# A change to a kernel

A Trainium2 kernel in raw Bass. Each change is traced through the code before it is run; then its result is given, and at the end why.

## The inputs

From the reference program:

~~~python
D_MODEL = 1024
BATCH = 1
SEQ = 512
DEPTH = 1
N_HEADS = 8
HEAD_DIM = 64
V_DIM = 2 * HEAD_DIM
QK_WIDTH = N_HEADS * 2 * HEAD_DIM
ATTN_WIDTH = N_HEADS * V_DIM
Q_BLOCK = 128
SSM_WIDTH = D_MODEL // 2
SSM_GROUP = 16
SSM_GROUPS = SSM_WIDTH // SSM_GROUP
SSM_STATE = 64
DT_MIN = 1e-3
DT_MAX = 1e-1
D_FF = 4 * D_MODEL
N_BUCKETS = 32
MAX_DISTANCE = 128
EPS = 1e-6
IN_WIDTH = 2 * QK_WIDTH + ATTN_WIDTH + SSM_WIDTH + 2 * D_MODEL
SPLITS = [QK_WIDTH, 2 * QK_WIDTH, 2 * QK_WIDTH + ATTN_WIDTH,
          2 * QK_WIDTH + ATTN_WIDTH + SSM_WIDTH,
          2 * QK_WIDTH + ATTN_WIDTH + SSM_WIDTH + D_MODEL]
kernel_name = 'hybrid_diffattn_s5_gated_block'
~~~

The reference program's inputs, by name, type and shape:

~~~text
x: float32 [1, 512, 1024]
g_mix: float32 [1, 1024]
w_in: float32 [1, 1024, 5632]
lambda_q1: float32 [1, 64]
lambda_k1: float32 [1, 64]
lambda_q2: float32 [1, 64]
lambda_k2: float32 [1, 64]
subln_g: float32 [1, 128]
rel_bias: float32 [32, 8]
ssm_a_re: float32 [1, 32, 64]
ssm_a_im: float32 [1, 32, 64]
ssm_log_dt: float32 [1, 32]
ssm_b_re: float32 [1, 32, 64, 16]
ssm_b_im: float32 [1, 32, 64, 16]
ssm_c_re: float32 [1, 32, 16, 64]
ssm_c_im: float32 [1, 32, 16, 64]
ssm_d: float32 [1, 512]
w_glu: float32 [1, 512, 2048]
w_out: float32 [1, 1024, 1024]
g_mlp: float32 [1, 1024]
w1: float32 [1, 1024, 4096]
w2: float32 [1, 4096, 1024]
g_final: float32 [1024]
~~~

## The kernel

This version passes the check below. Parts that the changes do not touch are left out, as marked.

~~~python
import math
from contextlib import ExitStack
import numpy as np
import concourse.bass as bass
from concourse import mybir
from concourse.alu_op_type import AluOpType as ALU
ACT = mybir.ActivationFunctionType
F32 = mybir.dt.float32
F32R = mybir.dt.float32r
P = 128
SEQ, D_MODEL = 512, 1024
N_HEADS, HEAD_DIM, V_DIM = 8, 64, 128
SSM_WIDTH, SSM_GROUP, SSM_GROUPS, SSM_STATE = 512, 16, 32, 64
D_FF = 4096
N_BUCKETS, MAX_DISTANCE = 32, 128
EPS = 1e-6
LAM_INIT = 0.8 - 0.6 * math.exp(-0.3 * 0)
MASKED = -1e30
TOK = SEQ // P
KT = D_MODEL // P
UT = SSM_WIDTH // P
PAIRS = SSM_GROUPS // 2
HALF = SEQ // 2
BIAS_W = 640
BLOCKS = N_HEADS * TOK
RING = 4
U_SSM, U_V, U_GA, U_QK, U_GS, U_GLU, U_OUT, U_MLP = 0, 4, 12, 20, 36, 44, 52, 60
N_UNITS = U_MLP + 64
COL_Q, COL_K, COL_V, COL_U, COL_GA, COL_GS = 0, 1024, 2048, 3072, 3584, 4608
B_SCORE, B_WT, B_O, B_QK, B_Y, B_BU, B_T = 0, 2, 3, 4, 5, 6, 4
# ... lines 31 to 38 left out
def build(nc, x, g_mix, w_in, lambda_q1, lambda_k1, lambda_q2, lambda_k2, subln_g, rel_bias,
# ... lines 40 to 43 left out
    at = {"next": base}
    def sb(name, shape, dt=F32, offset=None):
        size = 4 * int(np.prod(shape[1:]))
        if offset is None:
            offset = at["next"]
            at["next"] += (size + 31) // 32 * 32
        at[name] = offset
        return nc.alloc_sbuf_tensor_at(name, list(shape), dt, offset=offset)
    def sem(name):
        return ctx.enter_context(nc.semaphore(name))
    ident = sb("ident", [P, P])
    hT_hi = sb("hT_hi", [P, KT, SEQ], F32R)
    hT_lo = sb("hT_lo", [P, KT, SEQ], F32R)
# ... lines 57 to 59 left out
    mixA = sb("mixA", [P, TOK, D_MODEL])
    V = sb("V", [P, TOK, D_MODEL])
    uT = sb("uT", [P, UT, SEQ])
    E_re = sb("E_re", [P, PAIRS, HALF])
    BT = sb("BT", [P, 2, 2, UT, P])
    CT = sb("CT", [P, PAIRS, 2, 2, 32])
    E_im = sb("E_im", [P, PAIRS, HALF])
    rt = sb("rt", [P, 4, SEQ])
    st = sb("st", [P, 2, SEQ])
    qT = sb("qT", [P, 2, SEQ])
    kT = sb("kT", [P, 2, SEQ])
    bias = sb("bias", [P, 2, SEQ])
    Pm = sb("Pm", [P, 2, 2, SEQ])
    wT = sb("wT", [P, 2, SEQ])
    mag = sb("mag", [P, 5, PAIRS])
    coef = sb("coef", [P, 2, 2, PAIRS])
    pw = sb("pw", [P, 2, 2, PAIRS])
    pwt = sb("pwt", [P, 4, PAIRS])
    cols = sb("cols", [P, 2 * KT + UT])
# ... lines 79 to 86 stand in the diff
    rinv = sb("rinv", [P, 8, 2])
    cfac = sb("cfac", [P, 2, 1])
    nlam = sb("nlam", [P, 4])
    osq = sb("osq", [P, V_DIM])
    eps_t = sb("eps_t", [P, 1])
    halfpi = sb("halfpi", [P, 1])
    assert at["next"] <= nc.sbuf_usable_end, (at["next"], nc.sbuf_usable_end)
    pt = at["qT"]
    prm = sb("prm", [PAIRS, 20, P], offset=pt)
    b_nat = sb("b_nat", [P, 2, PAIRS, SSM_GROUP], offset=pt + 10240)
    c_nat = sb("c_nat", [P, 2, UT, 2, SSM_STATE], offset=pt + 12288)
    c_pk = sb("c_pk", [P, 2, PAIRS, SSM_GROUP], offset=pt + 16384)
    oneh = sb("oneh", [N_BUCKETS, BIAS_W], offset=pt + 18432)
    frow = sb("frow", [N_HEADS, BIAS_W], offset=pt + 20992)
    lamv = sb("lamv", [P, 2, 2, HEAD_DIM], offset=at["rt"] + 11264)
    cols_nat = sb("cols_nat", [2 * KT + UT, P], offset=pt + 23552)
    bb = sb("bb", [P, 2, PAIRS, 32], offset=at["rt"])
    bt = sb("bt", [P, 4, PAIRS, SSM_GROUP], offset=at["rt"] + 4096)
    rb = sb("rb", [N_BUCKETS, N_HEADS], offset=at["rt"] + 8192)
# ... lines 106 to 134 stand in the diff
    gates_done = sem("gates_done"); zt_used = sem("zt_used")
    cols_turned = sem("cols_turned"); cols_copied = sem("cols_copied")
    prep = sem("prep"); lam_dots = sem("lam_dots"); args_ready = sem("args_ready"); prm_ready = sem("prm_ready"); prm_copied = sem("prm_copied"); prep_act = sem("prep_act"); prm_turned = sem("prm_turned")
    table = sem("table"); bb_ready = sem("bb_ready"); bb_turned = sem("bb_turned")
    BT_ready = sem("BT_ready"); c_turned = sem("c_turned"); c_packed = sem("c_packed")
    bu_ready = sem("bu_ready"); bu_read = sem("bu_read"); ssm_step = sem("ssm_step")
    y_ready = sem("y_ready"); y_done = sem("y_done"); gelu_done = sem("gelu_done")
    gT_hi_done = sem("gT_hi_done"); gT_lo_done = sem("gT_lo_done")
    qk_copied = sem("qk_copied")
    score_ready = sem("score_ready"); score_read = sem("score_read"); nmax_ready = sem("nmax_ready")
    exp_done = sem("exp_done"); att_step = sem("att_step"); wT_ready = sem("wT_ready")
    wT_copied = sem("wT_copied"); pv_done = sem("pv_done"); o_squared = sem("o_squared")
    o_gated = sem("o_gated"); rsub_step = sem("rsub_step"); mixed_done = sem("mixed_done")
    f_relu = sem("f_relu"); f_hi_done = sem("f_hi_done")
    f_sq = sem("f_sq"); f_lo_done = sem("f_lo_done"); out_ready = sem("out_ready")
    NAT_OUT, NAT_END = 2 * TOK, 12 * TOK
# ... lines 151 to 155 left out
    def unit_source(u):
# ... lines 157 to 164 left out
        if u < U_GLU:
            return row_unit(w_in, 256 * ((u - U_GS) % 4), COL_GS + 512 * ((u - U_GS) // 4))
        if u < U_OUT:
            c = (u - U_GLU) // 2
            return row_unit(w_glu, 256 * ((u - U_GLU) % 2), (1 - c % 2) * D_MODEL + 512 * (c // 2))
        if u < U_MLP:
            return row_unit(w_out, 256 * ((u - U_OUT) % 4), 512 * ((u - U_OUT) // 4))
        kind, quarter = MLP_ORDER[(u - U_MLP) // 8]
        n = (u - U_MLP) % 8
        if kind == "up":
            return col_unit(w1, 1024 * quarter + P * n)
        return row_unit(w2, 1024 * quarter + 256 * (n % 4), 512 * (n // 4))
    MLP_ORDER = [("up", 0), ("up", 1), ("down", 0), ("up", 2), ("down", 1), ("up", 3), ("down", 2), ("down", 3)]
    def last_unit(c):
# ... lines 179 to 184 left out
        if c < 10:
            return U_GLU + 2 * (c - 6) + 1
        if c < 12:
            return U_OUT + 4 * (c - 10) + 3
        step = MLP_ORDER.index(("down", (c - 12) // 2))
        return U_MLP + 8 * step + 4 * ((c - 12) % 2) + 3
    def wait_rows(eng, c, t):
        if t < TOK - 1:
            eng.wait_ge(nat_ready, (TOK - 1) * c + t + 1)
        else:
            eng.wait_ge(unit_used, last_unit(c) + 1)
# ... lines 196 to 202 stand in the diff
            dst = raw[:, u % RING, :]
            src = unit_source(u)
            sp.dma_start(dst.rearrange("p (k n) -> p k n", k=src.shape[1]), src).then_inc(raw_in[u % RING], 16)
        def load_bias(h):
            if h >= 2:
                sp.wait_ge(score_read, 2 * TOK * (h - 1))
            else:
                sp.wait_ge(BT_ready, 4)
                sp.wait_ge(c_packed, 4)
                sp.wait_ge(table, 1)
                sp.wait_ge(frow_done, 16)
            src = bass.AP(frow_dram.tensor, h * P * BIAS_W + P - 1, [[BIAS_W - 1, P], [1, SEQ]])
            sp.dma_start(bias[:, h % 2, :], src).then_inc(bias_in[h % 2], 16)
        for u in range(N_UNITS):
# ... lines 217 to 219 left out
                load_bias(1)
            if U_QK + 6 <= u < U_QK + 6 + 2 * (N_HEADS - 2) and u % 2 == 0:
                load_bias((u - U_QK - 6) // 2 + 2)
            if u == U_OUT:
# ... lines 224 to 236 stand in the diff
        nc.gpsimd.memset(eps_t[:, :], EPS).then_inc(tiles_set, 1)
        nc.gpsimd.memset(halfpi[:, :], math.pi / 2).then_inc(tiles_set, 1)
        pool.wait_ge(ident_set, 1)
        nc.gpsimd.affine_select(out=ident[:, :], in_=ident[:, :], compare_op=ALU.not_equal, fill=1.0,
                                base=0, pattern=[[-1, P]], channel_multiplier=1).then_inc(ident_set, 1)
        nc.gpsimd.memset(bb[:, :, :, :], 0.0).then_inc(tiles_set, 1)
        nc.gpsimd.memset(CT[:, :, :, :, :], 0.0).then_inc(tiles_set, 1)
        nc.gpsimd.memset(E_re[:, :, 0:1], 1.0).then_inc(tiles_set, 1)
        nc.gpsimd.memset(E_im[:, :, 0:1], 0.0).then_inc(tiles_set, 1)
        for u in range(N_UNITS):
            pool.wait_ge(w_hi_done, u + 1)
            nc.gpsimd.tensor_tensor(w_lo[:, u % RING, :], raw[:, u % RING, :],
                                    w_hi[:, u % RING, :].bitcast(F32), ALU.subtract).then_inc(w_lo_done, 1)
    @block.scalar
# ... lines 251 to 263 stand in the diff
                         (bass.AP(lambda_k2.tensor, 0, [[0, P], [1, HEAD_DIM]]), lamv[:, 1, 1, :]),
                         (rel_bias, rb[:, :]), (onehot, oneh[:, :]),
                         (ssm_b_re[0].rearrange("(i two) s h -> (two s) i h", two=2), b_nat[:, 0, :, :]),
                         (ssm_b_im[0].rearrange("(i two) s h -> (two s) i h", two=2), b_nat[:, 1, :, :]),
# ... lines 268 to 271 left out
            act.dma_start(dst, src).then_inc(consts_in, 16)
        def split_hi(u):
            if u >= N_UNITS:
                return
            act.wait_ge(raw_in[u % RING], 16 * (u // RING + 1))
# ... lines 277 to 319 stand in the diff
            act.wait_ge(unit_used, U_SSM + u + 1)
            nc.scalar.activation(uT[:, u, :], ps[:, u, :], ACT.Identity).then_inc(u_copied, 1)
        def copy_c():
            for ri in range(2):
                act.wait_ge(c_turned, ri + 1)
                for g2 in range(2):
                    rows = slice(64 * g2, 64 * g2 + 64)
                    src = ps[rows, 4 + ri, :].rearrange("p (t j g h) -> p (t j) g h", t=UT, g=2, h=SSM_GROUP)
                    nc.scalar.activation(c_pk[rows, ri, :, :], src[:, :, g2, :], ACT.Identity).then_inc(c_packed, 1)
        def copy_bb(half):
            for n in (2 * half, 2 * half + 1):
                act.wait_ge(bb_turned, n + 1)
                nc.scalar.activation(BT[:, n // 2, n % 2, :, :].rearrange("p t s -> p (t s)"),
                                     ps[:, 6 + n % 2, :], ACT.Identity).then_inc(BT_ready, 1)
        for u in range(U_V, U_QK):
            split_hi(u + 2)
# ... lines 336 to 341 left out
            if last:
                for t in range(TOK):
                    wait_rows(act, c, t)
                    if c < 2:
                        nc.scalar.activation(V[:, t, 512 * c:512 * c + 512], ps[:, t, :],
                                             ACT.Identity).then_inc(nat_copied, 1)
                    else:
                        if c == 2:
                            act.wait_ge(table, 1)
                        nc.scalar.activation(mixA[:, t, 512 * (c - 2):512 * (c - 1)], ps[:, t, :], ACT.Tanh,
                                             scale=0.5).then_inc(nat_copied, 1)
        def copy_qk(v):
# ... lines 354 to 360 left out
            dst = (qT, kT)[v % 2][:, h % 2, :]
            nc.scalar.activation(dst, ps[:, B_QK, :], ACT.Identity,
                                 scale=(HEAD_DIM ** -0.5 if v % 2 == 0 else 1.0)).then_inc(qk_copied, 1)
        def exps(n):
            L = P * (n % TOK + 1)
            act.wait_ge(nmax_ready, n + 1)
            for m in range(2):
                nc.scalar.activation(Pm[:, n % 2, m, 0:L], Pm[:, n % 2, m, 0:L], ACT.Exp,
                                     bias=nmx[:, n % 2, m:m + 1],
                                     accum_out=sums[:, n % 2, m:m + 1]).then_inc(exp_done, 1)
        def copy_wT(n):
# ... lines 372 to 375 left out
            nc.scalar.activation(wT[:, n % 2, 0:L], ps[:, B_WT, 0:L], ACT.Identity).then_inc(wT_copied, 1)
        def square_o(h):
            act.wait_ge(pv_done, TOK * (h + 1))
            for i in range(TOK):
# ... lines 380 to 382 left out
                nc.scalar.activation(osq[:, :], ps[:, B_O, P * i:P * i + P], ACT.Square,
                                     scale=rinv[:, n % 8, 0:1],
                                     accum_out=ssq[:, i, h:h + 1]).then_inc(o_squared, 1)
        for v in range(2):
            split_hi(U_QK + v + 2)
            copy_qk(v)
        for n in range(BLOCKS + 2):
            h, i = n // TOK, n % TOK
            if n < BLOCKS:
                exps(n)
                if i % 2 == 0 and h < N_HEADS - 1:
                    split_hi(U_QK + 2 * (h + 1) + i // 2 + 2)
            if 1 <= n <= BLOCKS:
                copy_wT(n - 1)
            if i % 2 == 1 and h < N_HEADS - 1:
# ... lines 398 to 400 left out
        for u in range(U_GS, U_GLU):
            split_hi(u + 2)
            c = 4 + (u - U_GS) // 4
            if (u - U_GS) % 4 == 3:
                for t in range(TOK):
                    wait_rows(act, c, t)
                    nc.scalar.activation(mixS[:, t, 512 * (c - 4):512 * (c - 3)], ps[:, t, :], ACT.Tanh,
                                         scale=0.5).then_inc(nat_copied, 1)
        act.wait_ge(o_squared, BLOCKS)
        nc.scalar.activation(ssq[:, :, :], ssq[:, :, :], ACT.Sqrt, bias=eps_t[:, :],
                             scale=1.0 / V_DIM).then_inc(rsub_step, 1)
        for k in range(UT):
            act.wait_ge(y_done, k + 1)
            nc.scalar.activation(uT[:, k, :], uT[:, k, :], ACT.Gelu_apprx_tanh).then_inc(gelu_done, 1)
        for k in range(UT):
            act.wait_ge(gelu_done, k + 1)
            nc.scalar.activation(gT_hi[:, k, :], uT[:, k, :], ACT.Identity).then_inc(gT_hi_done, 1)
# ... lines 418 to 423 stand in the diff
                    wait_rows(act, c, t)
# ... lines 425 to 442 stand in the diff
                u = U_MLP + 8 * step + n
                split_hi(u + 2)
                if kind == "up":
                    act.wait_ge(unit_used, u + 1)
# ... lines 447 to 449 left out
                    nc.scalar.activation(fr[:, f % 2, :], ps[:, B_T + f % 4, :], ACT.Relu).then_inc(f_relu, 1)
                    act.wait_ge(f_relu, f + 1)
                    if quarter >= 2 and n == 0:
                        act.wait_ge(unit_used, U_MLP + 8 * (MLP_ORDER.index(("down", quarter - 2)) + 1))
# ... lines 454 to 465 stand in the diff
        def link(ins):
            steps[0] += 1
            ins.then_inc(prep, 1)
        def settle():
            dve.wait_ge(prep, steps[0])
        TT, TS, STT = nc.vector.tensor_tensor, nc.vector.tensor_scalar, nc.vector.scalar_tensor_tensor
        def turn_lo(g, k, gain):
            dve.wait_ge(hT_hi_done, KT * g + k + 1)
            src, hi = ps[:, B_T + k % 4, :], hT_hi[:, k, :].bitcast(F32)
            if gain is None:
                ins = TT(hT_lo[:, k, :], src, hi, ALU.subtract)
            else:
# ... lines 478 to 507 stand in the diff
        link(TS(nlam[:, 0:1], nlam[:, 0:1], -LAM_INIT, None, ALU.add))
        def prow(i):
            return prm[:, i, :]
        A_RE, A_IM, A_DT, TH, MAG, COS, SIN, TURNS, RED, ABS, LR, LI, DEN, T0, T1, CR, CI = range(17)
        dt_b = dtt[:, 1, :].unsqueeze(2).to_broadcast([PAIRS, 2, SSM_STATE])
# ... lines 513 to 516 left out
        settle()
# ... lines 518 to 521 left out
        link(TS(prow(TURNS), prow(TH), 1.0 / (2 * math.pi), BIG, ALU.mult, ALU.add))
        settle()
        link(TS(prow(TURNS), prow(TURNS), -BIG, None, ALU.add))
        settle()
        link(STT(out=prow(RED), in0=prow(TURNS), scalar=-C1, in1=prow(TH), op0=ALU.mult, op1=ALU.add))
        settle()
        link(STT(out=prow(RED), in0=prow(TURNS), scalar=-C2, in1=prow(RED), op0=ALU.mult, op1=ALU.add))
        settle()
        link(STT(out=prow(RED), in0=prow(TURNS), scalar=-C3, in1=prow(RED), op0=ALU.mult, op1=ALU.add))
        settle()
        TS(prow(RED), prow(RED), 3.1415925, -3.1415925, ALU.min, ALU.max).then_inc(args_ready, 1)
        dve.wait_ge(args_ready, 2)
        STT(out=prow(ABS), in0=prow(RED), scalar=-1.0, in1=prow(RED), op0=ALU.mult,
# ... lines 535 to 537 left out
        settle()
        link(TT(prow(DEN), prow(T0), prow(T1), ALU.add))
        settle()
        link(nc.vector.reciprocal(prow(DEN), prow(DEN)))
        dve.wait_ge(prep_act, 5)
# ... lines 543 to 560 left out
        nc.vector.sem_inc(prm_ready, 1)
        dve.wait_ge(prm_turned, 1)
        nc.vector.tensor_copy(mag[:, :, :].rearrange("p a i -> p (a i)"), ps[:, 7, 0:5 * PAIRS]).then_inc(prm_copied, 1)
        dve.wait_ge(prm_copied, 1)
        def coef_b(half):
# ... lines 566 to 569 left out
            else:
                dve.wait_ge(tiles_set, 3)
# ... lines 572 to 576 left out
            for ri in range(2):
                for g2 in range(2):
                    rows, cols = slice(64 * g2, 64 * g2 + 64), slice(16 * g2, 16 * g2 + 16)
                    TT(bb[rows, ri, :, cols], bt[rows, 2 * ri, :, :], bt[rows, 2 * ri + 1, :, :],
                       (ALU.subtract, ALU.add)[ri]).then_inc(bb_ready, 1)
# ... lines 582 to 585 left out
        dve.wait_ge(tiles_set, 6)
        dve.wait_ge(turned, KT)
# ... lines 588 to 630 left out
        for g2 in range(2):
            rows, cols = slice(64 * g2, 64 * g2 + 64), slice(16 * g2, 16 * g2 + 16)
# ... lines 633 to 638 left out
        nc.vector.sem_inc(table, 1)
# ... lines 640 to 642 left out
        def ssm_part(i, part):
# ... lines 644 to 657 left out
            elif part == 1:
                done(2)
                TT(t[0], t[0], t[1], ALU.add).then_inc(ssm_step, 1)
# ... lines 661 to 663 left out
                for k in range(2):
                    done(5 + k)
                    nc.vector.tensor_tensor_scan(rt[:, 2 * k + 1, :], decay, rt[:, 2 * k, :], 0.0,
                                                 ALU.mult, ALU.add).then_inc(ssm_step, 1)
# ... lines 668 to 676 left out
            else:
# ... lines 678 to 680 left out
                TT(s[1], s[1], t[3], ALU.add).then_inc(ssm_step, 1)
        def y_skip(ut):
            dve.wait_ge(y_ready, 4 * ut + 4)
            STT(out=uT[:, ut, :], in0=uT[:, ut, :], scalar=d_col[:, ut:ut + 1], in1=ps[:, B_Y, :],
                op0=ALU.mult, op1=ALU.add).then_inc(y_done, 1)
# ... lines 686 to 690 left out
        def gate_a(c):
            for t in range(TOK):
                dve.wait_ge(nat_copied, TOK * (2 + c) + t + 1)
                g = mixA[:, t, 512 * c:512 * c + 512].rearrange("p (h v) -> p h v", v=V_DIM)
                STT(out=g, in0=g, scalar=1.0, in1=gsub[:, :].unsqueeze(1).to_broadcast([P, 4, V_DIM]),
                    op0=ALU.add, op1=ALU.mult).then_inc(gates_done, 1)
# ... lines 697 to 700 left out
        def pre(n):
# ... lines 702 to 707 left out
            for m in range(2):
                nc.vector.tensor_tensor_reduce(
                    out=Pm[:, n % 2, m, 0:L], in0=ps[:, B_SCORE + m, 0:L],
                    in1=bias[:, h % 2, SEQ - L:SEQ], scale=1.0, scalar=-3e38,
                    op0=ALU.add, op1=ALU.max, accum_out=mx[:, n % 2, m:m + 1]).then_inc(score_read, 1)
            dve.wait_ge(score_read, 2 * n + 2)
            TS(nmx[:, n % 2, :], mx[:, n % 2, :], -1.0, None, ALU.mult).then_inc(nmax_ready, 1)
        def post(n):
            L = P * (n % TOK + 1)
            dve.wait_ge(exp_done, 2 * n + 2)
            nc.vector.reciprocal(rinv[:, n % 8, :], sums[:, n % 2, :]).then_inc(att_step, 1)
# ... lines 719 to 722 left out
            STT(out=Pm[:, n % 2, 0, 0:L], in0=Pm[:, n % 2, 1, 0:L], scalar=cfac[:, n % 2, :],
                in1=Pm[:, n % 2, 0, 0:L], op0=ALU.mult, op1=ALU.add).then_inc(att_step, 1)
        def gate_o(h):
            dve.wait_ge(o_squared, TOK * (h + 1))
            for i in range(TOK):
                n = TOK * h + i
                g = mixA[:, i, V_DIM * h:V_DIM * h + V_DIM]
                STT(out=g, in0=ps[:, B_O, P * i:P * i + P], scalar=rinv[:, n % 8, 0:1], in1=g,
                    op0=ALU.mult, op1=ALU.mult).then_inc(o_gated, 1)
        dve.wait_ge(gates_done, 2 * TOK)
        for n in range(BLOCKS + 2):
            h, i = n // TOK, n % TOK
            if n < BLOCKS:
# ... lines 736 to 742 left out
        def gate_s(c):
            for t in range(TOK):
                dve.wait_ge(nat_copied, TOK * (4 + c) + t + 1)
                g = mixS[:, t, 512 * c:512 * c + 512]
                TS(g, g, 0.25, 0.25, ALU.mult, ALU.add).then_inc(gates_done, 1)
# ... lines 748 to 752 left out
        for k in range(UT):
            dve.wait_ge(gT_hi_done, k + 1)
            TT(gT_lo[:, k, :], uT[:, k, :], gT_hi[:, k, :].bitcast(F32), ALU.subtract).then_inc(gT_lo_done, 1)
        for half in range(2):
            cols = slice(512 * half, 512 * half + 512)
            for t in range(TOK):
                n = TOK * half + t
                dve.wait_ge(nat_copied, TOK * (6 + half) + t + 1)
                dve.wait_ge(gates_done, 4 * TOK)
                STT(out=mixS[:, t, cols], in0=zt[:, n % 2, :], scalar=1.0, in1=mixS[:, t, cols],
                    op0=ALU.add, op1=ALU.mult).then_inc(zt_used, 1)
            if half == 0:
                dve.wait_ge(rsub_step, 1)
                nc.vector.reciprocal(rsub[:, :, :], ssq[:, :, :]).then_inc(rsub_step, 1)
            for t in range(TOK):
                wait_rows(dve, (7 + 2 * half), t)
                dve.wait_ge(zt_used, TOK * half + t + 1)
                TT(mixS[:, t, cols], ps[:, t, :], mixS[:, t, cols], ALU.mult).then_inc(nat_added, 1)
            dve.wait_ge(rsub_step, 2)
            dve.wait_ge(o_gated, BLOCKS)
            for t in range(TOK):
                dve.wait_ge(nat_added, TOK * half + t + 1)
                for h in range(4 * half, 4 * half + 4):
# ... lines 776 to 782 stand in the diff
            for t in range(TOK):
                wait_rows(dve, c, t)
# ... lines 785 to 795 stand in the diff
            if kind == "up":
                for n in range(8):
                    dve.wait_ge(f_relu, f + 1)
                    if f >= 2:
                        dve.wait_ge(f_lo_done, f - 1)
                    TT(fs[:, f % 2, :], fr[:, f % 2, :], fr[:, f % 2, :], ALU.mult).then_inc(f_sq, 1)
                    dve.wait_ge(f_sq, f + 1)
                    dve.wait_ge(f_hi_done, f + 1)
# ... lines 804 to 817 stand in the diff
    def _(pe):
        def mm3(dst, a_hi, a_lo, b_hi, b_lo, start, stop):
# ... lines 820 to 827 stand in the diff
            return mm
        def row_unit_mm(u, c, r, n_rows, hi, lo, ready, per_row):
            pe.wait_ge(w_lo_done, u + 1)
            for t in range(TOK):
                if r == 0:
                    nat_free(c, t)
                for k2 in range(2):
                    k = 2 * r + k2
                    if t == 0 and ready is not None:
                        pe.wait_ge(ready, per_row + k + 1)
                    wc = slice(512 * k2, 512 * k2 + 512)
                    tc_ = slice(P * t, P * t + P)
                    mm = mm3(ps[:, t, :], hi[:, k, tc_], lo[:, k, tc_], w_hi[:, u % RING, wc],
# ... lines 841 to 849 left out
        def nat_free(c, t):
            if c == 0:
                pe.wait_ge(u_copied, UT)
            elif c == 4:
                pe.wait_ge(score_read, 2 * BLOCKS)
                pe.wait_ge(wT_copied, BLOCKS)
                pe.wait_ge(o_gated, BLOCKS)
            elif c - 1 in COPIED:
# ... lines 858 to 873 stand in the diff
                mm.then_inc(turned, 1)
        def drive(i):
            j, ut = i % 4, i // 4
# ... lines 877 to 881 left out
            for c in range(2):
                for ri in range(2):
                    mm = nc.tensor.matmul(ps[:, B_BU + ri, HALF * c:HALF * c + HALF], BT[rows, c, ri, ut, :],
                                          uT[rows, ut, HALF * c:HALF * c + HALF], start=True, stop=True)
            mm.then_inc(bu_ready, 1)
        def readout(i):
# ... lines 888 to 893 left out
            for c in range(2):
                for ri in range(2):
                    mm = nc.tensor.matmul(ps[32 * j:32 * j + 32, B_Y, HALF * c:HALF * c + HALF],
                                          CT[:, i, c, ri, :], st[:, ri, HALF * c:HALF * c + HALF],
# ... lines 898 to 918 stand in the diff
                                     ident[0:PAIRS, 0:PAIRS])
        mm.then_inc(prm_turned, 1)
# ... lines 921 to 927 stand in the diff
                mm.then_inc(c_turned, 1)
        def turn_bb(half):
            for ri in range(2):
                pe.wait_ge(bb_ready, 4 * half + 2 * ri + 2)
                if half:
# ... lines 933 to 935 left out
                for ut in range(UT):
                    mm = nc.tensor.transpose(ps[:, 6 + ri, P * ut:P * ut + P],
# ... lines 938 to 970 left out
        def scores(n):
# ... lines 972 to 974 left out
            if n == 0:
                pe.wait_ge(nat_copied, 4 * TOK)
            else:
                pe.wait_ge(score_read, 2 * n)
# ... lines 979 to 983 left out
        def turn_w(n):
# ... lines 985 to 987 left out
            for j in range(n % TOK + 1):
                mm = nc.tensor.transpose(ps[:, B_WT, P * j:P * j + P], Pm[:, n % 2, 0, P * j:P * j + P],
                                         ident[:, :])
            mm.then_inc(wT_ready, 1)
        def pv(n):
# ... lines 993 to 996 left out
            for j in range(i + 1):
                mm = nc.tensor.matmul(ps[:, B_O, P * i:P * i + P], wT[:, n % 2, P * j:P * j + P],
                                      V[:, j, V_DIM * h:V_DIM * h + V_DIM], start=(j == 0), stop=(j == i))
            mm.then_inc(pv_done, 1)
        for n in range(BLOCKS + 2):
# ... lines 1002 to 1004 left out
            if n < BLOCKS:
                scores(n)
                if h < N_HEADS - 1:
# ... lines 1008 to 1012 left out
            if 1 <= n <= BLOCKS:
                turn_w(n - 1)
        for u in range(U_GS, U_GLU):
# ... lines 1016 to 1020 left out
                readout(12 + n // 2)
            elif n < 6:
                drive(13 + n // 2)
# ... lines 1024 to 1034 stand in the diff
                u = U_MLP + 8 * step + n
# ... lines 1036 to 1042 stand in the diff
                    unit_done(mm)
                    f += 1
                else:
                    row_unit_mm(u, 12 + 2 * quarter + n // 4, n % 4, 4, fT_hi[:, quarter % 2, :, :],
                                fT_lo[:, quarter % 2, :, :], f_lo_done, 8 * quarter)
    ctx.close()
_INS = ['x', 'g_mix', 'w_in', 'lambda_q1', 'lambda_k1', 'lambda_q2', 'lambda_k2', 'subln_g', 'rel_bias',
        'ssm_a_re', 'ssm_a_im', 'ssm_log_dt', 'ssm_b_re', 'ssm_b_im', 'ssm_c_re', 'ssm_c_im', 'ssm_d',
        'w_glu', 'w_out', 'g_mlp', 'w1', 'w2', 'g_final']
def kernel(**inputs):
# ... lines 1053 to 1062 left out
    out = nc.dram_tensor("out", (1, SEQ, D_MODEL), F32, kind="ExternalOutput").ap()
# ... lines 1064 to 1066 left out
~~~

## The check

Each version is built for the chip and then run in the instruction-level simulator with its race detector on. The run must end, and the outputs must be finite and agree with the reference within bounds. A version can fail by a data race, a semaphore race, a deadlock, NaN or inf, wrong values, a read of memory that it has not written, or a refusal by the build. The simulator fills memory that was never written with NaN and refuses most reads of bytes that still belong to an earlier tile.

## Change 1, to the kernel above

~~~diff
--- before.py
+++ after.py
@@ -79,8 +79,9 @@
     gsub = sb("gsub", [P, V_DIM])
     ssq = sb("ssq", [P, TOK, N_HEADS])
     rsub = sb("rsub", [P, TOK, N_HEADS])
-    ms = sb("ms", [P, 3, TOK])
+    ms = sb("ms", [P, 3, 2, TOK])
     rstd = sb("rstd", [P, 3, TOK])
+    rstd2 = sb("rstd2", [P, TOK])
     mx = sb("mx", [P, 2, 2])
     nmx = sb("nmx", [P, 2, 2])
     sums = sb("sums", [P, 2, 2])
@@ -106,29 +107,28 @@
     dtt = sb("dtt", [PAIRS, 2, 2], offset=at["rt"] + 8256)
     em = sb("em", [P, 2, PAIRS, HALF // 2], offset=at["mixA"])
     mixS = sb("mixS", [P, TOK, D_MODEL], offset=at["V"])
-    gT_hi = sb("gT_hi", [P, UT, SEQ], F32R, offset=at["E_re"])
-    gT_lo = sb("gT_lo", [P, UT, SEQ], F32R, offset=at["E_re"] + 8192)
-    zt = sb("zt", [P, 2, SEQ], offset=at["qT"])
-    junk = sb("junk", [P, D_MODEL], offset=at["Pm"])
+    gT_hi = sb("gT_hi", [P, UT, SEQ], F32R, offset=at["qT"])
+    gT_lo = sb("gT_lo", [P, UT, SEQ], F32R, offset=at["bias"])
+    zt = sb("zt", [P, 2, SEQ], offset=at["Pm"] + 4096)
+    junk = sb("junk", [P, D_MODEL], offset=at["wT"])
     x2 = sb("x2", [P, TOK, D_MODEL], offset=at["E_im"])
-    xn2 = sb("xn2", [P, TOK, D_MODEL], offset=at["mixA"])
     fT_hi = sb("fT_hi", [P, 2, KT, SEQ], F32R, offset=at["mixA"])
     fT_lo = sb("fT_lo", [P, 2, KT, SEQ], F32R, offset=at["mixA"] + 32768)
     fr = sb("fr", [P, 2, SEQ], offset=at["rt"])
     fs = sb("fs", [P, 2, SEQ], offset=at["rt"] + 4096)
-    gfin = sb("gfin", [P, D_MODEL], offset=at["kT"])
+    gfin = sb("gfin", [P, D_MODEL], offset=at["st"])
     assert at["fT_lo"] + 32768 <= at["E_im"]
     ps = ctx.enter_context(nc.psum_tensor("ps", [P, 8, 512], F32))
     g1_col, g2_col, d_col = cols[:, 0:KT], cols[:, KT:2 * KT], cols[:, 2 * KT:2 * KT + UT]
     frow_dram = nc.dram_tensor("frow_dram", [N_HEADS, P, BIAS_W], F32, kind="Internal").ap()
-    x_in = sem("x_in"); x_again = sem("x_again"); out_stored = sem("out_stored")
+    x_in = [sem(f"x_in{t}") for t in range(TOK)]; cols_in = sem("cols_in"); x_again = sem("x_again"); out_stored = sem("out_stored")
     consts_in = sem("consts_in"); prm_in = sem("prm_in"); gfin_in = sem("gfin_in")
     frow_out = sem("frow_out"); frow_done = sem("frow_done"); frow_mm = sem("frow_mm")
     bias_in = [sem(f"bias_in{i}") for i in range(2)]
     raw_in = [sem(f"raw_in{i}") for i in range(RING)]
     w_hi_done = sem("w_hi_done"); w_lo_done = sem("w_lo_done"); unit_used = sem("unit_used")
     ident_set = sem("ident_set"); tiles_set = sem("tiles_set")
-    x_sq = sem("x_sq"); x_rt = sem("x_rt"); x_rstd = sem("x_rstd"); x_scaled = sem("x_scaled")
+    x_sq = sem("x_sq"); ms_sum = sem("ms_sum"); scale_ready = sem("scale_ready"); x_rt = sem("x_rt"); x_rstd = sem("x_rstd"); x_scaled = sem("x_scaled")
     turned = sem("turned"); hT_hi_done = sem("hT_hi_done"); hT_lo_done = sem("hT_lo_done")
     u_copied = sem("u_copied")
     nat_ready = sem("nat_ready"); nat_copied = sem("nat_copied"); nat_added = sem("nat_added")
@@ -196,7 +196,7 @@
     @block.sync
     def _(sp):
         for t in range(TOK):
-            sp.dma_start(mixA[:, t, :], x[0, P * t:P * t + P, :]).then_inc(x_in, 16)
+            sp.dma_start(mixA[:, t, :], x[0, P * t:P * t + P, :]).then_inc(x_in[t], 16)
         def load_raw(u):
             if u >= RING:
                 sp.wait_ge(w_lo_done, u - RING + 1)
@@ -224,13 +224,12 @@
                 sp.wait_ge(y_done, UT)
                 for t in range(TOK):
                     sp.dma_start(x2[:, t, :], x[0, P * t:P * t + P, :]).then_inc(x_again, 16)
-                sp.wait_ge(score_read, 2 * BLOCKS)
                 sp.dma_start(gfin[:, :], bass.AP(g_final.tensor, 0, [[0, P], [1, D_MODEL]])).then_inc(gfin_in, 16)
         for t in range(TOK):
             sp.wait_ge(out_ready, t + 1)
             sp.dma_start(out[0, P * t:P * t + P, :], x2[:, t, :]).then_inc(out_stored, 16)
         sp.wait_ge(out_stored, 16 * TOK)
-    N_PRM, N_CONST = 3, 16
+    N_PRM, N_CONST, N_COLS = 3, 13, 3
     @block.gpsimd
     def _(pool):
         nc.gpsimd.memset(ident[:, :], 0.0).then_inc(ident_set, 1)
@@ -251,13 +250,25 @@
     def _(act):
         def col(src):
             return src.rearrange("(k p) -> k p", p=P)
+        for src, dst in ((col(g_mix[0]), cols_nat[0:KT, :]), (col(g_mlp[0]), cols_nat[KT:2 * KT, :]),
+                         (col(ssm_d[0]), cols_nat[2 * KT:, :])):
+            act.dma_start(dst, src).then_inc(cols_in, 16)
         for src, dst in ((ssm_log_dt[0].rearrange("(i two) -> i two", two=2), dtt[:, 0, :]),
                          (ssm_a_re[0].rearrange("(i two) s -> i (two s)", two=2), prm[:, 0, :]),
                          (ssm_a_im[0].rearrange("(i two) s -> i (two s)", two=2), prm[:, 1, :])):
             act.dma_start(dst, src).then_inc(prm_in, 16)
-        for src, dst in ((col(g_mix[0]), cols_nat[0:KT, :]), (col(g_mlp[0]), cols_nat[KT:2 * KT, :]),
-                         (col(ssm_d[0]), cols_nat[2 * KT:, :]),
-                         (bass.AP(subln_g.tensor, 0, [[0, P], [1, V_DIM]]), gsub[:, :]),
+        act.wait_ge(tiles_set, 2)
+        nc.scalar.activation(osq[:, 0:1], eps_t[:, :], ACT.Sqrt)
+        for t in range(TOK):
+            act.wait_ge(x_in[t], 16)
+            if t:
+                act.wait_ge(x_sq, t)
+            nc.scalar.activation(V[:, 0, :], mixA[:, t, :], ACT.Square,
+                                 accum_out=ms[:, 0, 0, t:t + 1]).then_inc(x_sq, 1)
+            act.wait_ge(x_sq, t + 1)
+            nc.scalar.activation(ms[:, 0, 1, t:t + 1], ms[:, 0, 0, t:t + 1], ACT.Sqrt, bias=eps_t[:, :],
+                                 scale=1.0 / D_MODEL).then_inc(x_rt, 1)
+        for src, dst in ((bass.AP(subln_g.tensor, 0, [[0, P], [1, V_DIM]]), gsub[:, :]),
                          (bass.AP(lambda_q1.tensor, 0, [[0, P], [1, HEAD_DIM]]), lamv[:, 0, 0, :]),
                          (bass.AP(lambda_k1.tensor, 0, [[0, P], [1, HEAD_DIM]]), lamv[:, 0, 1, :]),
                          (bass.AP(lambda_q2.tensor, 0, [[0, P], [1, HEAD_DIM]]), lamv[:, 1, 0, :]),
@@ -277,43 +288,30 @@
             if u >= RING:
                 act.wait_ge(unit_used, u - RING + 1)
             nc.scalar.activation(w_hi[:, u % RING, :], raw[:, u % RING, :], ACT.Identity).then_inc(w_hi_done, 1)
-        def row_stats(g, t, src):
-            nc.scalar.activation(junk[:, :], src, ACT.Square, accum_out=ms[:, g, t:t + 1]).then_inc(x_sq, 1)
-        def row_root(g):
-            act.wait_ge(x_sq, TOK * (g + 1))
-            act.wait_ge(tiles_set, 2)
-            nc.scalar.activation(ms[:, g, :], ms[:, g, :], ACT.Sqrt, bias=eps_t[:, :],
-                                 scale=1.0 / D_MODEL).then_inc(x_rt, 1)
         def turn_hi(g, k, gain):
             act.wait_ge(turned, KT * g + k + 1)
             kw = {} if gain is None else {"scale": gain[:, k:k + 1]}
             nc.scalar.activation(hT_hi[:, k, :], ps[:, B_T + k % 4, :], ACT.Identity, **kw).then_inc(hT_hi_done, 1)
-        for t in range(TOK):
-            if t == 0:
-                act.wait_ge(x_in, 16 * TOK)
-            else:
-                act.wait_ge(x_sq, t)
-            nc.scalar.activation(V[:, 0, :], mixA[:, t, :], ACT.Square,
-                                 accum_out=ms[:, 0, t:t + 1]).then_inc(x_sq, 1)
-        row_root(0)
-        split_hi(0)
-        split_hi(1)
-        act.wait_ge(prm_in, 16 * N_PRM)
-        nc.scalar.activation(dtt[:, 1, :], dtt[:, 0, :], ACT.Exp).then_inc(prep_act, 1)
-        act.wait_ge(lam_dots, 2)
-        nc.scalar.activation(nlam[:, 2:4], nlam[:, 0:2], ACT.Exp).then_inc(prep_act, 1)
         act.wait_ge(cols_turned, 1)
         nc.scalar.activation(cols[:, :], ps[:, 0, 0:2 * KT + UT], ACT.Identity).then_inc(cols_copied, 1)
         act.wait_ge(cols_copied, 1)
         for k in range(KT):
             turn_hi(0, k, g1_col)
+            if k == 1:
+                split_hi(0)
+            if k == 3:
+                split_hi(1)
+        act.wait_ge(prm_in, 16 * N_PRM)
+        nc.scalar.activation(dtt[:, 1, :], dtt[:, 0, :], ACT.Exp).then_inc(prep_act, 1)
+        act.wait_ge(lam_dots, 2)
+        nc.scalar.activation(nlam[:, 2:4], nlam[:, 0:2], ACT.Exp).then_inc(prep_act, 1)
         act.wait_ge(args_ready, 1)
         nc.scalar.activation(prm[:, 4, :], prm[:, 2, :], ACT.Exp).then_inc(prep_act, 1)
         act.wait_ge(args_ready, 3)
         nc.scalar.activation(prm[:, 6, :], prm[:, 8, :], ACT.Sin).then_inc(prep_act, 1)
         nc.scalar.activation(prm[:, 5, :], prm[:, 9, :], ACT.Sin, bias=halfpi[0:PAIRS, :],
                              scale=-1.0).then_inc(prep_act, 1)
-        act.wait_ge(frow_out, 1)
+        act.wait_ge(frow_out, 2)
         act.dma_start(frow_dram, frow[:, :].unsqueeze(1).to_broadcast([N_HEADS, P, BIAS_W])).then_inc(frow_done, 16)
         for u in range(U_SSM, U_V):
             split_hi(u + 2)
@@ -418,6 +416,9 @@
         for u in range(U_GLU, U_OUT):
             split_hi(u + 2)
             c = 6 + (u - U_GLU) // 2
+            if u == U_GLU + 6:
+                for k in range(0, 4):
+                    turn_hi(1, k, None)
             if (u - U_GLU) % 4 == 1:
                 for t in range(TOK):
                     n = TOK * ((c - 6) // 2) + t
@@ -425,18 +426,22 @@
                     if n >= 2:
                         act.wait_ge(zt_used, n - 1)
                     nc.scalar.activation(zt[:, n % 2, :], ps[:, t, :], ACT.Tanh, scale=0.5).then_inc(nat_copied, 1)
-        for k in range(KT):
-            turn_hi(1, k, None)
         for u in range(U_OUT, U_MLP):
             split_hi(u + 2)
-        for t in range(TOK):
-            act.wait_ge(nat_added, NAT_OUT + TOK + t + 1)
-            if t:
-                act.wait_ge(x_sq, TOK + t)
-            row_stats(1, t, x2[:, t, :])
-        row_root(1)
-        for k in range(KT):
+            if u == U_OUT + 1:
+                for k in range(4, 8):
+                    turn_hi(1, k, None)
+            if u == U_OUT + 6:
+                for k in range(0, 4):
+                    turn_hi(2, k, g2_col)
+        for k in range(4, 8):
             turn_hi(2, k, g2_col)
+        def half_stats(g, half, t, count, before):
+            act.wait_ge(nat_added, count)
+            if before:
+                act.wait_ge(x_sq, before)
+            nc.scalar.activation(junk[:, 0:512], x2[:, t, 512 * half:512 * half + 512], ACT.Square,
+                                 accum_out=ms[:, g, half, t:t + 1]).then_inc(x_sq, 1)
         f = 0
         for step, (kind, quarter) in enumerate(MLP_ORDER):
             for n in range(8):
@@ -454,12 +459,27 @@
                     nc.scalar.activation(fT_hi[:, quarter % 2, n, :], fr[:, f % 2, :],
                                          ACT.Square).then_inc(f_hi_done, 1)
                     f += 1
+                    if quarter == 0 and n >= 4:
+                        t = n - 4
+                        for half in range(2):
+                            half_stats(1, half, t, 4 * TOK, TOK + 2 * t + half)
+                        if t == 3:
+                            act.wait_ge(x_sq, 3 * TOK)
+                            act.wait_ge(ms_sum, 1)
+                            nc.scalar.activation(ms[:, 1, 1, :], ms[:, 1, 1, :], ACT.Identity, bias=eps_t[:, :],
+                                                 scale=1.0 / D_MODEL).then_inc(x_rt, 1)
         for t in range(TOK):
-            act.wait_ge(nat_added, NAT_END - TOK + t + 1)
-            if t:
-                act.wait_ge(x_sq, 2 * TOK + t)
-            row_stats(2, t, x2[:, t, :])
-        row_root(2)
+            half_stats(2, 0, t, NAT_END - TOK, 3 * TOK + t)
+        act.wait_ge(x_sq, 4 * TOK)
+        nc.scalar.activation(ms[:, 2, 0, :], ms[:, 2, 0, :], ACT.Identity, bias=eps_t[:, :],
+                             scale=1.0 / D_MODEL).then_inc(x_rt, 1)
+        nc.scalar.activation(osq[:, 0:1], eps_t[:, :], ACT.Sqrt)
+        for t in range(TOK):
+            half_stats(2, 1, t, NAT_END - TOK + t + 1, 4 * TOK + t)
+            act.wait_ge(x_sq, 4 * TOK + t + 1)
+            act.wait_ge(x_rt, TOK + 2)
+            nc.scalar.activation(ms[:, 2, 1, t:t + 1], ms[:, 2, 1, t:t + 1], ACT.Sqrt,
+                                 bias=ms[:, 2, 0, t:t + 1], scale=1.0 / D_MODEL).then_inc(x_rt, 1)
     @block.vector
     def _(dve):
         steps = [0]
@@ -478,30 +498,25 @@
                 ins = STT(out=hT_lo[:, k, :], in0=src, scalar=gain[:, k:k + 1], in1=hi,
                           op0=ALU.mult, op1=ALU.subtract)
             ins.then_inc(hT_lo_done, 1)
-        def scale_rows(g, src, dst):
-            dve.wait_ge(x_rt, g + 1)
-            nc.vector.reciprocal(rstd[:, g, :], ms[:, g, :]).then_inc(x_rstd, 1)
-            dve.wait_ge(x_rstd, g + 1)
-            for t in range(TOK):
-                TS(dst[:, t, :], src[:, t, :], rstd[:, g, t:t + 1], None, ALU.mult).then_inc(x_scaled, 1)
+        for t in range(TOK):
+            dve.wait_ge(x_rt, t + 1)
+            nc.vector.reciprocal(rstd[:, 0, t:t + 1], ms[:, 0, 1, t:t + 1]).then_inc(x_rstd, 1)
+            dve.wait_ge(x_rstd, t + 1)
+            TS(mixA[:, t, :], mixA[:, t, :], rstd[:, 0, t:t + 1], None, ALU.mult).then_inc(x_scaled, 1)
+        dve.wait_ge(cols_copied, 1)
+        for k in range(KT):
+            turn_lo(0, k, g1_col)
         dve.wait_ge(consts_in, 16 * N_CONST)
         for j in range(2):
-            TT(lamv[:, j, 0, :], lamv[:, j, 0, :], lamv[:, j, 1, :], ALU.mult).then_inc(prep, 1)
-        steps[0] = 2
+            link(TT(lamv[:, j, 0, :], lamv[:, j, 0, :], lamv[:, j, 1, :], ALU.mult))
         settle()
         for j in range(2):
             nc.vector.tensor_reduce(nlam[:, j:j + 1], lamv[:, j, 0, :], mybir.AxisListType.X,
                                     ALU.add).then_inc(lam_dots, 1)
         link(TS(gsub[:, :], gsub[:, :], (1.0 - LAM_INIT) * 0.5, None, ALU.mult))
-        scale_rows(0, mixA, mixA)
-        dve.wait_ge(cols_copied, 1)
-        for k in range(KT):
-            turn_lo(0, k, g1_col)
         dve.wait_ge(frow_mm, 1)
-        link(TS(frow[:, 0:512], ps[0:N_HEADS, 4, :], 1.0, None, ALU.mult))
-        link(TS(frow[:, 512:BIAS_W], ps[0:N_HEADS, 5, 0:BIAS_W - 512], 0.0, MASKED, ALU.mult, ALU.add))
-        settle()
-        nc.vector.sem_inc(frow_out, 1)
+        TS(frow[:, 0:512], ps[0:N_HEADS, 4, :], 1.0, None, ALU.mult).then_inc(frow_out, 1)
+        TS(frow[:, 512:BIAS_W], ps[0:N_HEADS, 5, 0:BIAS_W - 512], 0.0, MASKED, ALU.mult, ALU.add).then_inc(frow_out, 1)
         dve.wait_ge(prep_act, 2)
         link(TT(nlam[:, 0:1], nlam[:, 3:4], nlam[:, 2:3], ALU.subtract))
         settle()
@@ -776,7 +791,10 @@
                     hc = slice(V_DIM * h, V_DIM * h + V_DIM)
                     STT(out=mixA[:, t, hc], in0=mixA[:, t, hc], scalar=rsub[:, t, h:h + 1], in1=mixS[:, t, hc],
                         op0=ALU.mult, op1=ALU.add).then_inc(mixed_done, 1)
-        for k in range(KT):
+            if half == 0:
+                for k in range(0, 4):
+                    turn_lo(1, k, None)
+        for k in range(4, 8):
             turn_lo(1, k, None)
         dve.wait_ge(x_again, 16 * TOK)
         def add_chunk(c, index):
@@ -785,11 +803,17 @@
                 if index > 3:
                     dve.wait_ge(nat_added, TOK * (index - 2) + t + 1)
                 cols = slice(512 * (c % 2), 512 * (c % 2) + 512)
-                TT(x2[:, t, cols], x2[:, t, cols], ps[:, t, :], ALU.add).then_inc(nat_added, 1)
+                if c < 12:
+                    ins = TT(x2[:, t, cols], x2[:, t, cols], ps[:, t, :], ALU.add)
+                else:
+                    ins = STT(out=x2[:, t, cols], in0=ps[:, t, :], scalar=rstd2[:, t:t + 1], in1=x2[:, t, cols],
+                              op0=ALU.mult, op1=ALU.add)
+                ins.then_inc(nat_added, 1)
         add_chunk(10, 2)
+        for k in range(0, 4):
+            turn_lo(2, k, g2_col)
         add_chunk(11, 3)
-        scale_rows(1, x2, xn2)
-        for k in range(KT):
+        for k in range(4, 8):
             turn_lo(2, k, g2_col)
         f = 0
         for kind, quarter in MLP_ORDER:
@@ -804,14 +828,20 @@
                     TT(fT_lo[:, quarter % 2, n, :], fs[:, f % 2, :], fT_hi[:, quarter % 2, n, :].bitcast(F32),
                        ALU.subtract).then_inc(f_lo_done, 1)
                     f += 1
+                if quarter == 0:
+                    dve.wait_ge(x_sq, 3 * TOK)
+                    TT(ms[:, 1, 1, :], ms[:, 1, 0, :], ms[:, 1, 1, :], ALU.add).then_inc(ms_sum, 1)
+                    dve.wait_ge(x_rt, TOK + 1)
+                    nc.vector.reciprocal(rstd2[:, :], ms[:, 1, 1, :]).then_inc(scale_ready, 1)
+                    dve.wait_ge(scale_ready, 1)
             else:
                 for half in range(2):
                     add_chunk(12 + 2 * quarter + half, 4 + 2 * quarter + half)
-        dve.wait_ge(x_rt, 3)
-        nc.vector.reciprocal(rstd[:, 2, :], ms[:, 2, :]).then_inc(x_rstd, 1)
-        dve.wait_ge(x_rstd, 3)
         dve.wait_ge(gfin_in, 16)
         for t in range(TOK):
+            dve.wait_ge(x_rt, TOK + 2 + t + 1)
+            nc.vector.reciprocal(rstd[:, 2, t:t + 1], ms[:, 2, 1, t:t + 1]).then_inc(x_rstd, 1)
+            dve.wait_ge(x_rstd, TOK + t + 1)
             STT(out=x2[:, t, :], in0=x2[:, t, :], scalar=rstd[:, 2, t:t + 1], in1=gfin[:, :],
                 op0=ALU.mult, op1=ALU.mult).then_inc(out_ready, 1)
     @block.tensor
@@ -820,8 +850,13 @@
             nc.tensor.matmul(dst, a_hi, b_hi, start=start, stop=False)
             nc.tensor.matmul(dst, a_hi, b_lo, start=False, stop=False)
             return nc.tensor.matmul(dst, a_lo, b_hi, start=False, stop=stop)
+        mlp_first = U_MLP
         def col_mm(u, bank, ks):
             for k in ks:
+                if u == U_SSM:
+                    pe.wait_ge(hT_lo_done, k + 1)
+                elif u == mlp_first:
+                    pe.wait_ge(hT_lo_done, 2 * KT + k + 1)
                 c = slice(P * k, P * k + P)
                 mm = mm3(ps[:, bank, :], w_hi[:, u % RING, c], w_lo[:, u % RING, c],
                          hT_hi[:, k, :], hT_lo[:, k, :], k == 0, k == KT - 1)
@@ -858,16 +893,17 @@
                 pe.wait_ge(nat_copied, TOK * COPIED[c - 1] + t + 1)
             else:
                 pe.wait_ge(nat_added, TOK * ADDED[c - 1] + t + 1)
-        def turn(g, src, ready, count):
-            for k in range(KT):
+        def turn(g, ks, src, ready, count):
+            pe.wait_ge(ready, count)
+            for k in ks:
                 if k >= 4:
                     pe.wait_ge(hT_lo_done, KT * g + k - 3)
                 elif g == 1:
                     pe.wait_ge(qk_copied, 2 * N_HEADS)
+                    pe.wait_ge(nat_copied, 5 * TOK)
                     pe.wait_ge(y_done, UT)
                 elif g == 2:
                     pe.wait_ge(hT_lo_done, 2 * KT)
-                pe.wait_ge(ready, count(k))
                 for t in range(TOK):
                     mm = nc.tensor.transpose(ps[:, B_T + k % 4, P * t:P * t + P], src[:, t, P * k:P * k + P],
                                              ident[:, :])
@@ -898,21 +934,21 @@
                                           start=(ri == 0), stop=(ri == 1), tile_position=(0, 32 * j))
             mm.then_inc(y_ready, 1)
         pe.wait_ge(ident_set, 2)
-        pe.wait_ge(consts_in, 16 * N_CONST)
+        pe.wait_ge(cols_in, 16 * N_COLS)
         nc.tensor.transpose(ps[:, 0, 0:2 * KT + UT], cols_nat[:, :],
                             ident[0:2 * KT + UT, 0:2 * KT + UT]).then_inc(cols_turned, 1)
-        turn(0, mixA, x_scaled, lambda k: TOK)
-        pe.wait_ge(consts_in, 16 * N_CONST)
-        pe.wait_ge(hT_lo_done, 6)
-        nc.tensor.matmul(ps[0:N_HEADS, 4, :], rb[:, :], oneh[:, 0:512], start=True, stop=True)
-        nc.tensor.matmul(ps[0:N_HEADS, 5, 0:BIAS_W - 512], rb[:, :], oneh[:, 512:BIAS_W], start=True,
-                         stop=True).then_inc(frow_mm, 1)
+        turn(0, range(KT), mixA, x_scaled, TOK)
         for u in range(U_SSM, U_V):
             pe.wait_ge(w_lo_done, u + 1)
             if u == 0:
-                pe.wait_ge(hT_lo_done, KT)
+                pe.wait_ge(cols_copied, 1)
             mm = col_mm(u, u, range(KT))
             unit_done(mm)
+            if u == 1:
+                pe.wait_ge(consts_in, 16 * N_CONST)
+                nc.tensor.matmul(ps[0:N_HEADS, 4, :], rb[:, :], oneh[:, 0:512], start=True, stop=True)
+                nc.tensor.matmul(ps[0:N_HEADS, 5, 0:BIAS_W - 512], rb[:, :], oneh[:, 512:BIAS_W], start=True,
+                                 stop=True).then_inc(frow_mm, 1)
         pe.wait_ge(prm_ready, 1)
         for n, row in enumerate((4, 5, 6, 15, 16)):
             mm = nc.tensor.transpose(ps[:, 7, PAIRS * n:PAIRS * n + PAIRS], prm[:, row, :],
@@ -921,7 +957,7 @@
         def turn_c():
             for ri in range(2):
                 if ri == 0:
-                    pe.wait_ge(frow_out, 1)
+                    pe.wait_ge(frow_out, 2)
                 for ut in range(UT):
                     mm = nc.tensor.transpose(ps[:, 4 + ri, P * ut:P * ut + P],
                                              c_nat[:, ri, ut, :, :].rearrange("p a s -> p (a s)"), ident[:, :])
@@ -1024,11 +1060,16 @@
         for u in range(U_GLU, U_OUT):
             n = u - U_GLU
             row_unit_mm(u, 6 + n // 2, n % 2, 2, gT_hi, gT_lo, gT_lo_done, 0)
-        turn(1, mixA, mixed_done, lambda k: 16 * (k // 4) + 16)
+            if n == 5:
+                turn(1, range(0, 4), mixA, mixed_done, 16)
         for u in range(U_OUT, U_MLP):
             n = u - U_OUT
+            if n == 1:
+                turn(1, range(4, 8), mixA, mixed_done, 32)
             row_unit_mm(u, 10 + n // 4, n % 4, 4, hT_hi, hT_lo, hT_lo_done, KT)
-        turn(2, xn2, x_scaled, lambda k: 2 * TOK)
+            if n == 6:
+                turn(2, range(0, 4), x2, nat_added, 3 * TOK)
+        turn(2, range(4, 8), x2, nat_added, 4 * TOK)
         f = 0
         for step, (kind, quarter) in enumerate(MLP_ORDER):
             for n in range(8):
@@ -1036,7 +1077,7 @@
                 if kind == "up":
                     pe.wait_ge(w_lo_done, u + 1)
                     if f < 4:
-                        pe.wait_ge(hT_lo_done, 3 * KT)
+                        pe.wait_ge(hT_lo_done, 2 * KT + 4 + f + 1)
                     else:
                         pe.wait_ge(f_relu, f - 3)
                     mm = col_mm(u, B_T + f % 4, range(KT))
~~~

### Trace

1. Hunks in order.
- Tiles: `ms` becomes [P,3,2,TOK]; `rstd2` is new.
- Overlays: `gT_hi` moves to qT, `gT_lo` to bias, `zt` to Pm+4096, `junk` to wT, `gfin` to st; `xn2` goes.
- Semaphores: `x_in` per tile, `cols_in`, `ms_sum`, `scale_ready` are new.
- SP: per-tile `x_in`; the `score_read` wait before `gfin` goes; N_CONST is 13, N_COLS 3.
- ACT start: cols and prm DMAs first, Sqrt warm-up into `osq`, per-tile statistics, then constants; `split_hi(0)`, `split_hi(1)` inside `turn_hi(0)`; `frow_out` target 2.
- ACT GLU/OUT: `turn_hi(1, 0..3)` at U_GLU+6, `turn_hi(1, 4..7)` at U_OUT+1, `turn_hi(2, 0..3)` at U_OUT+6, the rest after; new `half_stats`.
- DVE: per-tile scaling, `turn_lo(0)` before constants, `turn_lo(1, 0..3)` inside half 0, `turn_lo(2)` split, down chunks scaled by `rstd2`.
- PE: waits in `col_mm`, `turn` split, the frow matmuls after u==1, turns placed at GLU n==5, OUT n==1 and n==6.

2. Overlays in bytes from qT: qT 0-4096, kT to 8192, bias to 12288, Pm to 20480, wT to 24576. `gT_hi` takes 0-8192, `gT_lo` 8192-16384, `zt` 16384-20480, `junk` 20480-24576. They are disjoint. Does PE still read Pm when `zt` is written? ACT's `copy_wT` waits on the last `wT_ready` of PE before any of this, and the GS rows follow `nat_free(4)` with `score_read` 64 and `wT_copied` 32. Closed. `gfin` in st (4096 bytes) loads after `sp.wait_ge(y_done, UT)`, which implies every readout of st. Closed.

3. Start of ACT. cols takes 3 DMAs, leaving subln_g, four lambdas, rel_bias, onehot, two b tiles and the omitted rest. The old total 16 minus 3 is 13. Per tile: t=0 waits `x_in[0]` 16, Square gives `x_sq` 1, Sqrt gives `x_rt` 1; t=3 gives 4 and 4. DVE waits `x_rt` t+1, writes `rstd[:, 0, t]`, waits `x_rstd` t+1, scales `mixA[:, t]`; PE waits `x_scaled` 4. The warm-up reads `eps_t` after `tiles_set` 2, whose first increment is that memset. Its `osq` write has no increment, but later ACT instructions carry `x_sq`, which ACT waits on before any other `osq` write, and the Trainium skill's page "TensorE: Matmul & The Clock Gate" calls ACT strict FIFO. Closed.

4. Prep. Can the moved frow matmuls block the start? PE u=0 and u=1 need `w_lo_done` 1 and 2, from splits at k=1 and k=3 of `turn_hi(0)`. These come before ACT's waits on `lam_dots` and `frow_out`. PE then raises `frow_mm`, and DVE raises `frow_out` to 2. Banks 4 and 5 are free since `col_mm` at u=0 waited `hT_lo_done` 8. `turn_c` waits `frow_out` 2. The `prep` count stays with `steps[0]`: two dots by `link`, gsub the third. Closed.

5. GLU on PE. Units n=0,1 are c=6; n=2,3 c=7; n=4,5 c=8; n=6,7 c=9. After n==5, `turn(1, range(0, 4), mixA, mixed_done, 16)` needs half 0's 16 mixes. Those need c=6 and c=7 only, plus `rsub_step` 2 and `o_gated`. PE reaches and passes this wait, transposes into banks 4-7 and raises `turned` from 8 to 12. The c=8 matmuls themselves need bank t free, which DVE's reads of c=7 give. PE is not the blocker.

6. GLU on ACT. At u=U_GLU+1, c=6, n=0..3: `if n >= 2: act.wait_ge(zt_used, n - 1)` asks 1 and 2, which DVE half 0 gives as it consumes zt. At u=U_GLU+5, (u-U_GLU)%4 is 1 and c=8, so n = 4*1+t = 4,5,6,7, with waits `zt_used` 3, 4, 5, 6. DVE half 0 raises `zt_used` to exactly 4. So t=0 and t=1 pass, while t=2 (n=6) needs 5, which is the first `STT(... in0=zt ...)` of half 1.

7. Can DVE reach that instruction of half 1? After half 0's mixes stands `if half == 0: for k in range(0, 4): turn_lo(1, k, None)`. It is inside the half loop, before half 1 begins. `turn_lo(1, 0)` begins with `dve.wait_ge(hT_hi_done, KT * g + k + 1)`, that is 9. The eight `turn_hi(0)` calls bring `hT_hi_done` to 8. The ninth increment is `turn_hi(1, 0, None)` on ACT.

8. Where does ACT issue it? Under `if u == U_GLU + 6`, one trip after the U_GLU+5 trip of step 6. ACT's stream is in order, so it stands at `zt_used >= 5` with t=2 of U_GLU+5 and never gets to `turn_hi(1, 0)`. DVE stands at `hT_hi_done >= 9` and never issues the fifth `zt_used`. Does another increment break the cycle? `zt_used` is raised only by DVE's zt STT, and `hT_hi_done` only in `turn_hi`. `zt` has two slots for four rows, so ACT cannot run ahead either. In the old order `turn_lo(1)` stood after both halves and `turn_hi(1)` after all GLU units, so there was no cycle. The new cycle is closed on every schedule.

9. What follows the hang, briefly. PE goes on to U_GLU+6, where `nat_free(9, 0)` is met by the n=4 copy, but row t=2 needs a copy that never comes. SP then stops on its ring.

10. The rest, briefly. `nat_added` is 8 after GLU, 12 after chunk 10, 16 after chunk 11, matching 3*TOK and 4*TOK. `x_sq` runs 4, then 12 (3*TOK), 16 and 20; `x_rt` 4, 5, 6, then 7 to 10, matching DVE's TOK+2+t+1. MLP f=0 waits `hT_lo_done` 21, the bank 4 reader, and `col_mm` then waits 17 to 24. The deferred scale is sound: relu(rz)^2 = r^2 relu(z)^2, with `rstd2` = 1/(mean+eps). No printed line there fails.

11. Weighing. No earlier race or bad read was found in the start-up sections. The certain fault is the cycle between ACT (`zt_used` 5 before `turn_hi(1,0)`) and DVE (`hT_hi_done` 9 before half 1). It does not depend on timing. The forecast is a run that stops with both engines waiting in the GLU phase.

Verdict before the run: it deadlocks (chance of passing: 3 in 100).

### Result

The version deadlocked.

~~~text
DeadlockException: Deadlock detected!
simulate(): machine quiescent with 46 timeline(s) still parked — deadlock:
  core 0 I-1303: parked on SemWait { wait: SyncWait { sync_type: semaphore, id: 138, ant_name: Some("zt_used"), wait_mode: sem_ge_imm, wait_value: Some(5), wait_reg: None }, receive_overhead_ns: 8 }
  core 0 I-257: parked on SemWait { wait: SyncWait { sync_type: semaphore, id: 120, ant_name: Some("w_lo_done"), wait_mode: sem_ge_imm, wait_value: Some(53), wait_reg: None }, receive_overhead_ns: 0 }
  core 0 I-3019: parked on SemWait { wait: SyncWait { sync_type: semaphore, id: 131, ant_name: Some("hT_hi_done"), wait_mode: sem_ge_imm, wait_value: Some(9), wait_reg: None }, receive_overhead_ns: 7 }
  core 0 I-519: parked on SemWait { wait: SyncWait { sync_type: semaphore, id: 119, ant_name: Some("w_hi_done"), wait_mode: sem_ge_imm, wait_value: Some(53), wait_reg: None }, receive_overhead_ns: 35 }
[cut]
~~~

## Trying a fix

Steps 7 and 8 already found this fault. I-1303 is ACT parked on `zt_used` 5, and I-3019 is DVE parked on `hT_hi_done` 9. A repair must let ACT issue `turn_hi(1, 0..3)` before it asks for the fifth `zt_used`; both `w_hi_done` and `w_lo_done` 53 only follow.

~~~diff
--- before.py
+++ after.py
@@ -417,5 +417,5 @@
             split_hi(u + 2)
             c = 6 + (u - U_GLU) // 2
-            if u == U_GLU + 6:
+            if u == U_GLU + 5:
                 for k in range(0, 4):
                     turn_hi(1, k, None)
~~~

At U_GLU+5 ACT now turns tiles 0 to 3 before the copies of c=8. PE's turn after n==5 needs only half 0's 16 `mixed_done`, and c=8 waits for c=7's adds, so nothing there depends on the new copies. DVE then passes `hT_hi_done` 9 to 12 and enters half 1, which gives `zt_used` 5. Bank and count checks through OUT and MLP hold on paper; the remaining risk is a fault in the phases that the hang hid. Chance of passing: 86 in 100.

The patched version passed the check.

The pass confirms that the cycle is gone, and the patch cures the fault; it was not run on a chip. It gives up an overlap: the c=8 copies now wait for half 0's mixes and transposes. "A repair must let ACT issue" is too strong: DVE's `turn_lo(1, 0..3)` could instead stand after half 1's `zt` loop. "needs only half 0's 16 `mixed_done`" is false: `turn` also waits on `qk_copied`, `nat_copied` and `y_done`. That c=8 waits for c=7's adds rests on the left-out contents of `COPIED` and `ADDED`.

## Why change 1 failed

The rule comes from the code: each engine's stream runs in order, so a wait is met only if its producer does not stand, on another engine, behind a wait that this stream feeds later. In the original kernel both turns came after their whole loops, which kept the two-slot `zt` hand-off free of them. The same semaphore waits would hang a chip (not run there).

The trace in hindsight. The forecast of a deadlock was right. Steps 6 to 8 decided it, with the pair and values that the message prints. Recounted, these hold: `zt_used` 3, 4, 5, 6 against a supply of 4; `hT_hi_done` 9 against 8; `turned` 8 to 12; `x_rt` 7 to 10. Step 9's stop of SP agrees with the parked `w_lo_done`. Step 2's claim about `copy_wT` waiting on `wT_ready` rested on left-out lines, as did the contents of `COPIED` and `ADDED` behind step 5. The patched version, which leaves the overlays, early statistics and `rstd2` scaling unchanged, passes, so the simulator found no fault in them.

To carry over. When a step that waits on another engine is moved ahead of instructions that free a buffer's slots, find where the other engine issues its producer, and check that this engine need not first wait for a slot that is freed only after the moved step.
